# A change to a kernel

A Trainium2 kernel in raw Bass. Each change is traced through the code before it is run; then its result is given, and at the end why.

## The inputs

From the reference program:

~~~python
D_MODEL = 1024
BATCH = 1
SEQ = 256
DEPTH = 1
A_HEADS = 8
A_HEAD_DIM = 64
A_WIDTH = A_HEADS * A_HEAD_DIM
DILATED_PATTERNS = ((128, 1), (512, 4), (2048, 16))
BAND_BLOCK = 128
B_HEADS = 4
QK_NOPE_DIM = 128
QK_ROPE_DIM = 64
QK_HEAD_DIM = QK_NOPE_DIM + QK_ROPE_DIM
V_HEAD_DIM = 128
Q_LORA_RANK = 256
KV_LORA_RANK = 256
B_WIDTH = B_HEADS * V_HEAD_DIM
ROPE_THETA = 10000.0
Q_BLOCK = 128
MIX_WIDTH = A_WIDTH + B_WIDTH
IN_PROJ_WIDTH = 3 * A_WIDTH + Q_LORA_RANK + KV_LORA_RANK + QK_ROPE_DIM
NUM_BUCKETS = 32
MAX_DISTANCE = 2048
N_EXPERTS = 32
TOP_K = 4
D_FF = D_MODEL
SWIGLU_LIMIT = 7.0
SWIGLU_ALPHA = 1.702
EXPERT_BLOCK = 256
RMS_EPS = 1e-6
kernel_name = 'hybrid_dilated_mla_moe_block'
_drawn_inputs = setup_inputs
def setup_inputs(seed: int = 0) -> dict:
    key = jax.random.key(seed)
    ks = jax.random.split(key, 20)
    f32 = jnp.float32
    def nrm(k, shape, scale):
        return jax.random.normal(k, shape, f32) * scale
    def gain(k, shape):
        return 1.0 + 0.02 * jax.random.normal(k, shape, f32)
    L = DEPTH
    return {
        'x': nrm(ks[0], (BATCH, SEQ, D_MODEL), 1.0),
        'attn_norm_g': gain(ks[1], (L, D_MODEL)),
        'w_in': nrm(ks[2], (L, D_MODEL, IN_PROJ_WIDTH), D_MODEL ** -0.5),
        'a_q_norm_g': gain(ks[3], (L, A_HEAD_DIM)),
        'a_k_norm_g': gain(ks[4], (L, A_HEAD_DIM)),
        'rel_bias': nrm(ks[5], (NUM_BUCKETS, A_HEADS), 0.5),
        'q_a_norm_g': gain(ks[6], (L, Q_LORA_RANK)),
        'w_q_b': nrm(ks[7], (L, Q_LORA_RANK, B_HEADS * QK_HEAD_DIM), Q_LORA_RANK ** -0.5),
        'kv_a_norm_g': gain(ks[8], (L, KV_LORA_RANK)),
        'w_kv_b': nrm(ks[9], (L, KV_LORA_RANK, B_HEADS * (QK_NOPE_DIM + V_HEAD_DIM)), KV_LORA_RANK ** -0.5),
        'b_q_norm_g': gain(ks[10], (L, QK_HEAD_DIM)),
        'b_k_norm_g': gain(ks[11], (L, QK_HEAD_DIM)),
        'w_out': nrm(ks[12], (L, MIX_WIDTH, D_MODEL), MIX_WIDTH ** -0.5),
        'ffn_norm_g': gain(ks[13], (L, D_MODEL)),
        'router_w': nrm(ks[14], (L, D_MODEL, N_EXPERTS), D_MODEL ** -0.5),
        'router_b': nrm(ks[15], (L, N_EXPERTS), 0.01),
        'w_gate_up': nrm(ks[16], (L, N_EXPERTS, D_MODEL, 2 * D_FF), D_MODEL ** -0.5),
        'b_gate_up': nrm(ks[17], (L, N_EXPERTS, 2 * D_FF), 0.02),
        'w_down': nrm(ks[18], (L, N_EXPERTS, D_FF, D_MODEL), D_FF ** -0.5),
        'b_down': nrm(ks[19], (L, N_EXPERTS, D_MODEL), 0.02),
    }
def setup_inputs(seed=0):
    import zlib
    import numpy as np
    out = dict(_drawn_inputs(seed))
    spreads = {}
    factors = {'attn_norm_g': 3.108,
     'a_q_norm_g': 2.935,
     'a_k_norm_g': 6.662,
     'q_a_norm_g': 4.427,
     'b_q_norm_g': 3.984,
     'b_k_norm_g': 4.424,
     'b_gate_up': 5.194,
     'b_down': 21.341,
     'kv_a_norm_g': 3.209,
     'ffn_norm_g': 2.863,
     'router_b': 10.185}
    for name, (base, spread) in spreads.items():
        noise = np.random.default_rng([zlib.crc32(name.encode()), seed]).standard_normal(out[name].shape)
        drawn = base * np.exp(spread * noise) if base else spread * noise
        out[name] = jnp.asarray(drawn.astype(out[name].dtype))
    for name, factor in factors.items():
        out[name] = (out[name] * factor).astype(out[name].dtype)
    return out
~~~

## The kernel

This version passes the check below. Parts that the changes do not touch are left out, as marked.

~~~python
from contextlib import ExitStack
import numpy as np
import concourse.bass as bass
from concourse import mybir
F32 = mybir.dt.float32
BF16 = mybir.dt.bfloat16
I32 = mybir.dt.int32
ALU = mybir.AluOpType
ACT = mybir.ActivationFunctionType
AX = mybir.AxisListType.X
P = 128
SEQ, D = 256, 1024
TT = SEQ // P
KD = D // P
HALF = 512
# ... lines 16 to 22 left out
EXPERTS, TOP_K, FF = 32, 4, 1024
LIMIT, ALPHA = 7.0, 1.702
EPS = 1e-6
BUCKETS, MAX_DIST = 32, 2048
NEG = -1e30
LOW = -3e38
SLOT = 64
# ... lines 30 to 33 left out
NCHUNK, DCHUNK = 4, 2
def constants():
    eye = np.eye(P, dtype=np.float32)
    iota = np.tile(np.arange(1, 65, dtype=np.float32), (P, 1))
    before = np.triu(np.ones((P, P), np.float32), 1)
# ... lines 39 to 42 left out
    ang = np.arange(SEQ, dtype=np.float32)[:, None] * inv[None, :]
# ... lines 44 to 52 left out
    half = BUCKETS // 2
    log_b = half + (np.log(df / half) / np.float32(np.log(MAX_DIST / half)) * half).astype(np.int32)
    bucket = np.where(d < half, np.maximum(d, 0), np.minimum(log_b, BUCKETS - 1))
# ... lines 56 to 62 left out
class Steps:
    def __init__(self, sem, names):
        self.sem, self.names, self.next = sem, list(names), 0
        assert len(set(self.names)) == len(self.names)
    def at(self, name):
        return self.names.index(name) + 1
    def done(self, name, instruction):
        assert self.names[self.next] == name, (self.names[self.next], name)
        self.next += 1
        instruction.then_inc(self.sem, 1)
def layer_kernel(nc, x, attn_norm_g, w_in, a_q_norm_g, a_k_norm_g, rel_bias, q_a_norm_g, w_q_b, kv_a_norm_g,
                 w_kv_b, b_q_norm_g, b_k_norm_g, w_out, ffn_norm_g, router_w, router_b, w_gate_up, b_gate_up,
                 w_down, b_down, c_all, c_rel, out):
    with ExitStack() as ctx:
        def sb(name, shape, dt=F32):
            return ctx.enter_context(nc.sbuf_tensor(name, shape, dt))
        def sem(name):
            return ctx.enter_context(nc.semaphore(name))
        ring = sb("ring", [P, 2 * KD * 2 * FF])
        dring = sb("dring", [P, 2 * KD * D])
        GU = [ring[:, b * KD * 2 * FF:(b + 1) * KD * 2 * FF].rearrange("p (k n) -> p k n", k=KD) for b in range(2)]
        DN = [dring[:, b * KD * D:(b + 1) * KD * D].rearrange("p (k n) -> p k n", k=KD) for b in range(2)]
        late = dring[:, KD * D:]
        xs = late[:, 4096:6144].rearrange("p (t n) -> p t n", t=TT)
        hn = sb("hn", [P, TT, D])
        work = sb("work", [P, 4352])
        ident = sb("ident", [P, P])[:, :]
        iota = sb("iota", [P, 64])[:, :]
        eye3 = sb("eye3", [P, EXPERTS])[:, :]
        b_gu = sb("b_gu", [P, HALF])[:, :]
# ... lines 93 to 97 left out
        onehot = sb("onehot", [P, 2, SLOT])
# ... lines 99 to 108 left out
        GT, y_flat, xe_flat, sel_flat, selG_flat, hT, gu_flat = (wcut(n) for n in (256, 1024, 1024, 256, 256, 512, 1024))
        assert w0 == 4352
        y_sb = y_flat.rearrange("p (h n) -> p h n", h=2)
        xeT = xe_flat.rearrange("p (k j) -> p k j", k=KD)
        sel = sel_flat.rearrange("p (t j) -> p t j", t=TT)
        selG = selG_flat.rearrange("p (t j) -> p t j", t=TT)
        g_sb, u_sb = gu_flat[:, 0:512], gu_flat[:, 512:1024]
        sqw = work[:, 0:1280]
        zeros = y_flat[:, 0:HALF]
# ... lines 118 to 121 left out
        hT_last = xe_flat[:, 0:512]
        w_router = hT[:, 0:256].rearrange("p (k e) -> p k e", k=KD)
        k_rot = hT[:, 256:384].rearrange("p (t r) -> p t r", t=TT)
        gq_rope, gk_rope = hT[:, 384:448], hT[:, 448:512]
        causal = gu_flat[:, 0:256]
        cos2 = gu_flat[:, 256:384].rearrange("p (t r) -> p t r", t=TT)
        sin2 = gu_flat[:, 384:512].rearrange("p (t r) -> p t r", t=TT)
        before, ones = gu_flat[:, 640:768], gu_flat[:, 768:896]
        row_id, expert_id = gu_flat[:, 896:897], gu_flat[:, 897:897 + EXPERTS]
# ... lines 131 to 148 left out
        qTa = tcut(4 * SEQ).rearrange("p (h t) -> p h t", h=4)
        kTa = tcut(4 * SEQ).rearrange("p (h t) -> p h t", h=4)
        qTn = tcut(4 * SEQ).rearrange("p (h t) -> p h t", h=4)
        kTn = tcut(4 * SEQ).rearrange("p (h t) -> p h t", h=4)
        qTr = tcut(4 * SEQ)[:, 0:2 * SEQ].rearrange("p (h t) -> p h t", h=2)
        kTr = tcut(4 * SEQ)[:, 0:2 * SEQ].rearrange("p (h t) -> p h t", h=2)
        bias_a = tcut(A_HEADS * SEQ).rearrange("p (h t) -> p h t", h=A_HEADS)
# ... lines 156 to 170 left out
        mixT = [late[:, 6144 + t * D:6144 + (t + 1) * D].rearrange("p (k t) -> p k t", k=KD) for t in range(TT)]
# ... lines 172 to 203 left out
        rel_pos = [rcut(TT) for _ in range(2)]
        slot_gate = [rcut(TT) for _ in range(2)]
        R = gu_flat
# ... lines 207 to 217 left out
        PAIR = 2 * SLOT
        FINE = 3
        y_out = ring[:, 0:2 * D].rearrange("p (t n) -> p t n", t=TT)
        bank = [ctx.enter_context(nc.psum_tensor(f"bank{i}", [P, HALF], F32)) for i in range(8)]
# ... lines 222 to 238 left out
        place_of = {(t, h): (n, j) for n, (t, hs) in heads_of.items() for j, h in enumerate(hs)}
# ... lines 240 to 247 left out
        ps_gate, ps_up, ps_a, ps_b = (bank[(len(jobs) + n) % 8] for n in range(4, 8))
        jobs += [(n, "dve", n if n[:4] != "rank" else f"posr{n[4]}") for n in tail]
        tail_done = ("oP00", "oP10", "hT00", "oP01", "hT10", "hT01", "oP11a", "lg0", "oP11b", "rank0", "oP11", "hT11", "lg1", "rank1")
        job_at = {n: i for i, (n, _, _) in enumerate(jobs)}
        def bank_of(name):
            return bank[bank_at[job_at[name]]]
        gate_of, up_of, down_of = (ps_gate, ps_a), (ps_up, ps_b), (ps_up, ps_a)
        y_acc = [[bank_of(f"oP{t}{h}") for h in range(2)] for t in range(TT)]
        pe_steps, dve_steps, act_steps, pool_steps = sem("pe_steps"), sem("dve_steps"), sem("act_steps"), sem("pool_steps")
        def first_home(k):
            ps, k0 = (ps_gate, 0) if k < 2 else (ps_a, 2) if k < 6 else (ps_b, 6)
            return ps, (k - k0) * PAIR
        PE = Steps(pe_steps, list(first_done) + [n for n, _, _ in jobs[:-len(tail)] if n not in first_done] + list(tail_done) + ["cnt", "cum", "gateT", "table"])
# ... lines 261 to 270 left out
        DVE = Steps(dve_steps,
                    ["busy", "gA", "xT00", "xT01", "rx0", "rel", "xT10", "xT11", "rx1", "rc0", "gB", "ga", "gb", "cT0", "rc1", "cT1"]
                    + [f"{n}{t}" for t in range(2) for n in ("sumq", "rq", "sumk", "addk", "rk", "sumA", "rAq", "rAk", "nscale", "kpe", "kscale")]
                    + [f"{n}{t}" for t in range(2) for n in ("tnq", "taq")]
                    + [f"s0h{h}" for h in range(0, 4)] + ["max00"] + [f"s0h{h}" for h in range(4, 8)] + ["max01"]
                    + [f"s0h{h}" for h in range(8, 12)] + ["max02"]
# ... lines 277 to 289 left out
        POOL = Steps(pool_steps,
                     ["half", "px0", "px1"]
                     + [f"{n}{t}" for t in range(2) for n in ("pc", "gk", "kc", "ks1", "ks2", "kadd")]
                     + [f"{n}{t}" for t in range(2) for n in ("gq", "qc", "qs1", "qs2", "qadd", "pq", "pk", "pa")]
                     + ["n00", "n01", "n02", "n10", "n11", "zero_G", "p20", "p21", "zero_y"])
        ld = {n: sem("ld_" + n) for n in ("x0", "x0b", "x1", "g_attn", "gains", "ident", "const", "wCK0", "wCK1", "wCK2", "wCK3", "wCK4", "wCK6", "wQ", "wV", "lora", "rel", "small", "wout0", "wout1",
                                          "bias_a", "b_gu", "b_dn", "gain_pk")}
        st_rev, st_bias = sem("st_rev"), sem("st_bias")
        st_out = sem("st_out")
        gu_loaded = [[sem(f"gu_loaded{b}{c}") for c in range(NCHUNK)] for b in range(2)]
        dn_loaded = [sem(f"dn_loaded{b}") for b in range(2)]
        gu_last = [[sem(f"gu_last{b}{c}") for c in range(NCHUNK)] for b in range(2)]
        gu_used, dn_used = sem("gu_used"), sem("dn_used")
        select_steps, sel_ready, onehot_ready = sem("select_steps"), sem("sel_ready"), sem("onehot_ready")
        xet_done, xet_ready = sem("xet_done"), sem("xet_ready")
        xet_first_done, xet_first_ready = sem("xet_first_done"), sem("xet_first_ready")
        gu_first, gu_half = sem("gu_first"), sem("gu_half")
        gt_done, gt_ready = sem("gt_done"), sem("gt_ready")
        gate_ready, up_ready, upgate_ready = sem("gate_ready"), sem("up_ready"), sem("upgate_ready")
# ... lines 309 to 316 stand in the diff
            return t[:, c * (KD // NCHUNK):(c + n) * (KD // NCHUNK), :]
        def gu_dram(e, c, n=1):
            w = w_gate_up[e] if isinstance(e, int) else w_gate_up[bass.ds(e, 1)].rearrange("a d f -> (a d) f")
            return w.rearrange("(p k) f -> p k f", k=KD)[:, c * (KD // NCHUNK):(c + n) * (KD // NCHUNK), :]
        def dn_whole(e):
            w = w_down[e] if isinstance(e, int) else w_down[bass.ds(e, 1)].rearrange("a d f -> (a d) f")
            return w.rearrange("(p k) f -> p k f", p=P)
        def dn_dram(e, c):
            return dn_whole(e)[:, c * (KD // DCHUNK):(c + 1) * (KD // DCHUNK), :]
        def dn_fill(b, c):
            return DN[b][:, c * (KD // DCHUNK):(c + 1) * (KD // DCHUNK), :]
        SLABS = ((0, 1), (1, 1), (2, 1), (3, 1), (4, 2), (6, 2))
        block = ctx.enter_context(nc.Block())
        @block.sync
        def _(sp):
            w_rows = w_in[0].rearrange("(k p) n -> p k n", p=P)
            w_out_rows = w_out[0].rearrange("(k p) n -> p k n", p=P)
            sp.dma_start(xs[:, 0, 0:HALF], x[0, 0:P, 0:HALF]).then_inc(ld["x0"], 16)
            sp.dma_start(xs[:, 0, HALF:D], x[0, 0:P, HALF:D]).then_inc(ld["x0b"], 16)
            for k, n in SLABS:
                sp.dma_start(w_ce[:, k:k + n], w_rows[:, k:k + n, C_COL:IN_W]).then_inc(ld[f"wCK{k}"], 16)
                sp.dma_start(w_k[:, k:k + n], w_rows[:, k:k + n, 512:1024]).then_inc(ld[f"wCK{k}"], 16)
                if k == 4:
                    sp.dma_start(xs[:, 1, :], x[0, P:SEQ, :]).then_inc(ld["x1"], 16)
            sp.dma_start(iota, c_all[:, P:P + 64]).then_inc(ld["const"], 16)
            sp.dma_start(eye3, c_all[:, P + 64:C_SMALL]).then_inc(ld["const"], 16)
            sp.dma_start(gu_flat[:, 0:C_ALL_W - C_SMALL], c_all[:, C_SMALL:]).then_inc(ld["const"], 16)
# ... lines 344 to 347 left out
            for j in range(4):
                sp.dma_start(b_raw[j * EXPERTS:(j + 1) * EXPERTS, :], b_gate_up[0][:, j * HALF:(j + 1) * HALF]).then_inc(ld["b_gu"], 16)
            sp.dma_start(w_out_sb[0], w_out_rows[:, :, 0:HALF]).then_inc(ld["wout0"], 16)
            sp.dma_start(w_out_sb[1], w_out_rows[:, :, HALF:D]).then_inc(ld["wout1"], 16)
# ... lines 352 to 365 left out
            def first_down(b, c, k0, n):
                sp.dma_start(dn_fill(b, c)[:, k0:k0 + n, :], dn_dram(b, c)[:, k0:k0 + n, :]).then_inc(dn_loaded[b], 16)
# ... lines 368 to 390 left out
            def fetch_first():
# ... lines 392 to 400 left out
                for n in range(2 * DCHUNK):
                    b, c = n // DCHUNK, n % DCHUNK
                    sp.wait_ge(dn_used, n + 1)
                    sp.dma_start(dn_fill(b, c), dn_dram(e[b], c)).then_inc(dn_loaded[b], 16)
            def fetch(i, fine):
                e = [expert(i * 2 + (b + 2)) for b in range(2)]
                m = 1 if fine else 2
                for b in range(2):
                    for c in range(0, NCHUNK, m):
                        sp.wait_ge(gu_used, i * (2 * NCHUNK) + (b * NCHUNK + c + m))
                        sp.dma_start(fill(GU[b], c, m), gu_dram(e[b], c, m)).then_inc(gu_loaded[b][c - c % 2], 16)
                for b in range(2):
                    if fine:
                        for c in range(DCHUNK):
                            sp.wait_ge(dn_used, i * (2 * DCHUNK) + (b * DCHUNK + c + 1))
                            sp.dma_start(dn_fill(b, c), dn_dram(e[b], c)).then_inc(dn_loaded[b], 16)
                    else:
                        sp.wait_ge(dn_used, i * (2 * DCHUNK) + (b + 1) * DCHUNK)
                        sp.dma_start(DN[b], dn_whole(e[b])).then_inc(dn_loaded[b], 16)
            def fetch_last(i):
                e = [expert(i * 2 + (b + 2)) for b in range(2)]
                for b in range(2):
# ... lines 423 to 433 stand in the diff
            sp.wait_ge(dve_steps, DVE.at("main_e"))
            with sp.Fori(1, FINE) as i:
                fetch(i, True)
# ... lines 437 to 447 stand in the diff
            def begin(name):
                n = job_at[name]
                last_here = [m for m in range(n) if bank_at[m] == bank_at[n]][-1:]
                for m in last_here:
                    _, engine, step = jobs[m]
                    if engine == "dve":
                        pe.wait_ge(dve_steps, DVE.at(step))
                    else:
                        pe.wait_ge(act_steps, ACTS.at(step))
                return bank_of(name)
            def keep_busy(columns):
                nc.tensor.matmul(bank[7][:, 0:columns], zeros[:, 0:P], zeros[:, 0:columns], start=True, stop=True)
            pe.wait_ge(dve_steps, DVE.at("busy"))
            keep_busy(HALF)
            keep_busy(3 * P)
            pe.wait_ge(ld["ident"], 16)
            pe.wait_ge(ld["g_attn"], 16)
            b = begin("gA")
            PE.done("gA", nc.tensor.transpose(b[:, 0:8], gr_a, ident[0:8, 0:8]))
            def turn_in(t):
                pe.wait_ge(ld[f"x{t}"], 16)
                for g in range(2):
# ... lines 470 to 472 left out
                    for j in range(4):
                        last = nc.tensor.transpose(b[:, j * P:(j + 1) * P], xs[:, t, (4 * g + j) * P:(4 * g + j + 1) * P], ident)
# ... lines 475 to 480 left out
            def latent(t):
                pe.wait_ge(dve_steps, DVE.at(f"cT{t}"))
                for name, k0, w, n0, n in (("qba", 0, wqb, 0, 384), ("qbb", 0, wqb, 384, 384), ("kva", 2, wkvb, 0, 512), ("kvb", 2, wkvb, 512, 512)):
                    b = begin(f"{name}{t}")
                    for k in range(2):
                        last = nc.tensor.matmul(b[:, 0:n], cT[:, k0 + k, t * P:(t + 1) * P], w[:, k, n0:n0 + n], start=k == 0, stop=k == 1)
# ... lines 487 to 496 left out
            def turn_latent(t):
                b = begin(f"cT{t}")
                pe.wait_ge(act_steps, ACTS.at(f"pE{t}"))
                for j in range(4):
                    last = nc.tensor.transpose(b[:, j * P:(j + 1) * P], pr[:, t, C_COL + j * P:C_COL + (j + 1) * P], ident)
# ... lines 502 to 514 left out
            for k0, n in SLABS:
                slab(1, k0, n, banks)
                if k0 == 3:
                    pe.wait_ge(ld["gains"], 16 * GAIN_DMAS)
                    b = begin("gB")
                    PE.done("gB", nc.tensor.transpose(b[:, 0:16], gr, ident[0:16, 0:16]))
# ... lines 521 to 531 left out
            def turn(name, blocks):
                b = begin(name)
                for j, src in enumerate(blocks):
                    last = nc.tensor.transpose(b[:, j * P:(j + 1) * P], src, ident)
# ... lines 536 to 547 left out
            def scores(t, even, odd):
# ... lines 549 to 553 left out
                for pair in zip(*(heads_of[n][1] for n in (even, odd))):
                    outs = [banks[place_of[t, h][0]][:, place_of[t, h][1] * nk:(place_of[t, h][1] + 1) * nk] for h in pair]
                    if pair[0] < A_HEADS:
                        for n, h, o in zip((even, odd), pair, outs):
                            r = slice(64 * (h % 2), 64 * (h % 2) + 64)
                            last[n] = nc.tensor.matmul(o, qTa[r, h // 2, t * P:(t + 1) * P], kTa[r, h // 2, 0:nk], start=True, stop=True)
                    else:
                        for h, o in zip(pair, outs):
                            nc.tensor.matmul(o, qTn[:, h - A_HEADS, t * P:(t + 1) * P], kTn[:, h - A_HEADS, 0:nk], start=True, stop=False)
                        for n, h, o in zip((even, odd), pair, outs):
                            g = h - A_HEADS
                            r = slice(64 * (g % 2), 64 * (g % 2) + 64)
# ... lines 566 to 575 left out
            for g in range(3):
                pe.wait_ge(pool_steps, POOL.at(f"n0{g}"))
# ... lines 578 to 627 left out
            def turn_x(t, g):
                pe.wait_ge(dve_steps, DVE.at(f"oP{t}{g}"))
                turn(f"hT{t}{g}", [xs[:, t, (4 * g + j) * P:(4 * g + j + 1) * P] for j in range(4)])
            def logits(t, ks, b):
                for k in ks:
                    if k % 4 == 0:
                        pe.wait_ge(dve_steps, DVE.at(f"hT{t}{k // 4}"))
# ... lines 635 to 656 left out
            def gather(blocks):
                for k in blocks:
                    o = (ps_a if k < KD // 2 else ps_b)[:, (k % 4) * PAIR:(k % 4 + 1) * PAIR]
# ... lines 660 to 662 left out
            def gather_first(blocks, t):
                for k in blocks:
                    ps, at = first_home(k)
                    last = nc.tensor.matmul(ps[:, at:at + PAIR], hn[:, t, k * P:(k + 1) * P], sel[:, t, :], start=False, stop=t == TT - 1,
                                            skip_group_check=True)
# ... lines 668 to 679 left out
            nc.tensor.matmul(ps_gate[:, 2 * PAIR:4 * PAIR], ident, hn[:, 0, 0:SEQ], start=False, stop=True, skip_group_check=True)
# ... lines 681 to 684 left out
            def scatter():
                for t in range(TT):
                    for h in range(2):
                        nc.tensor.matmul(y_acc[t][h][:, :], GT[:, t * P:(t + 1) * P], y_sb[:, h, :],
                                         start=False, stop=False, skip_group_check=True)
            def add_bias(b):
                for u, ps in enumerate((gate_of[b], up_of[b])):
                    for h in range(2):
                        rows = slice((2 * u + h) * EXPERTS, (2 * u + h + 1) * EXPERTS)
                        nc.tensor.matmul(ps[64 * h:64 * h + 64, :], onehot[rows, b, :], b_gu[rows, :], start=False, stop=False,
                                         tile_position=(rows.start, 64 * h))
            def half_columns(w, h):
                return w.rearrange("p (q h c) -> p q h c", h=2, c=4)[:, :, h, :]
            def gate_up_rows(b, rows):
                for k in rows:
                    for u, ps in enumerate((gate_of[b], up_of[b])):
                        for h in range(2):
                            last = nc.tensor.matmul(ps[64 * h:64 * h + 64, :], xeT[:, k, b * SLOT:(b + 1) * SLOT],
# ... lines 703 to 727 left out
            def turn_hidden(n):
                pe.wait_ge(h_ready, n + 1)
                for c in range(4):
                    last = nc.tensor.transpose(ps_gate[:, c * P:(c + 1) * P], g_sb[:, c * P:(c + 1) * P], ident)
                last.then_inc(t_done, 1)
            def place_rows(i):
                pe.wait_ge(sel_ready, i * 2 + 1)
                pe.wait_ge(up_ready, i * 2 + 2)
                for t in range(TT):
                    last = nc.tensor.transpose(ps_b[:, t * P:(t + 1) * P], selG[:, t, :], ident)
                last.then_inc(gt_done, 1)
            def down(b):
                for c in range(DCHUNK):
                    for k in range(4):
                        o = k * P + c * SLOT
                        for h in range(2):
                            last = nc.tensor.matmul(down_of[b][64 * h:64 * h + 64, :], hT[:, o:o + SLOT], DN[b][:, c * 4 + k, h * HALF:(h + 1) * HALF],
                                                    start=c == 0 and k == 0, stop=c == DCHUNK - 1 and k == 3)
                    last.then_inc(dn_used, 1)
            def down_both(i, dn_count):
# ... lines 748 to 752 left out
                pe.wait_ge(sel_ready, i * 2 + 2)
# ... lines 754 to 760 left out
            def first_pair():
# ... lines 762 to 777 left out
                for t in range(TT):
                    last = nc.tensor.transpose(gate_ps[:, t * P:(t + 1) * P], gate[:, t, :], ident)
# ... lines 780 to 792 left out
                place_rows(0)
                down_both(0, 64)
            def pair_of_experts(i, fine):
# ... lines 796 to 806 left out
                place_rows(i)
                down_both(i, i * 32 + 64 if fine else (i + 7) * 16)
            cnt_ps, cum_ps, table_ps = ps_b[0:EXPERTS, 0:1], ps_b[0:EXPERTS, 8:9], ps_b[:, 64:64 + 3 * MORE]
            gate_ps = ps_a[0:EXPERTS, 0:SEQ]
            pe.wait_ge(act_steps, ACTS.at("b_gu"))
            def last_pair(i):
                gate_up_last(i, 0, range(0, 2))
                pe.wait_ge(onehot_ready, i * 2 + 1)
                add_bias(0)
                gate_up_last(i, 0, range(2, 4))
                pe.wait_ge(y_ready, i * 2 + 1)
                scatter()
                gate_up_last(i, 1, range(0, 2))
                pe.wait_ge(onehot_ready, i * 2 + 2)
                add_bias(1)
# ... lines 822 to 846 stand in the diff
            turns_less = pe.value_load(turns[0:1, 0:1], min_val=EXPERTS // 2 - 1, max_val=(EXPERTS + MAX_MORE) // 2 - 1)
            with pe.Fori(1, FINE + 1) as i:
                pair_of_experts(i, True)
# ... lines 850 to 864 stand in the diff
                act.wait_ge(act_steps, ACTS.at(name))
            act.dma_start(ident, c_all[:, 0:P]).then_inc(ld["ident"], 16)
            act.dma_start(gr_a, attn_norm_g[0].rearrange("(k p) -> k p", p=P)).then_inc(ld["g_attn"], 16)
            def square_x(t):
                act.wait_ge(ld[f"x{t}"], 16)
                if t == 0:
                    act.wait_ge(ld["x0b"], 16)
                ACTS.done(f"sqx{t}", nc.scalar.activation(sq[:, 0:D], xs[:, t, :], ACT.Square, scale=float(D) ** -0.5, accum_out=r_x[:, t:t + 1]))
                own(f"sqx{t}")
            square_x(0)
            act.dma_start(rel_tab, c_rel[:, :]).then_inc(ld["rel"], 16)
            act.dma_start(rel_sb, rel_bias[:, :]).then_inc(ld["rel"], 16)
            for at, g, n in ((0, ffn_norm_g, 8), (8, q_a_norm_g, 2), (10, kv_a_norm_g, 2)):
                act.dma_start(gr[at:at + n, :], g[0].rearrange("(k p) -> k p", p=P)).then_inc(ld["gains"], 16)
            for at, g in ((12, a_q_norm_g), (13, a_k_norm_g)):
# ... lines 880 to 889 left out
            def scaled(name, o, n, r):
                act.wait_ge(pe_steps, PE.at(name))
                ACTS.done(name, nc.scalar.activation(o, bank_of(name)[:, 0:n], ACT.Copy, scale=r))
# ... lines 893 to 911 left out
            act.dma_start(bias_a, bass.AP(dram_bias, P - 1, [[A_HEADS * 384 - 1, P], [384, A_HEADS], [1, SEQ]])).then_inc(ld["bias_a"], 16)
# ... lines 913 to 934 left out
            def copied(name, o, i):
                act.wait_ge(pe_steps, PE.at(name))
                ACTS.done(name, nc.scalar.activation(o, i, ACT.Copy))
# ... lines 938 to 940 left out
            for t in range(TT):
                cols = slice(t * P, (t + 1) * P)
                copied(f"tnk{t}", kTn[:, :, cols], of(f"tnk{t}"))
                copied(f"trq{t}", qTr[:, :, cols], of(f"trq{t}", 2))
                copied(f"trk{t}", kTr[:, :, cols], of(f"trk{t}", 2))
                copied(f"tak{t}", kTa[:, :, cols], of(f"tak{t}"))
# ... lines 947 to 953 left out
            for g in range(3):
                copied(f"P0{g}", probT0[:, g * 512:(g + 1) * 512], bank_of(f"P0{g}")[:, :])
            exponentials(1, range(8, 12))
            scaled("pV1", pr[:, 1, 1024:1536], 512, r_x[:, 1:2])
            copied("vA0", mixT[0][:, 0:4, :], of("vA0"))
            for g in range(0, 6, 2):
                copied(f"P1{g}", probT1[g], bank_of(f"P1{g}")[:, :])
            copied("vA1", mixT[1][:, 0:4, :], of("vA1"))
            act.wait_ge(ld["b_gu"], 64)
            for u in range(2):
                for h in range(2):
                    for part in range(2):
                        rows = slice((2 * u + h) * EXPERTS, (2 * u + h + 1) * EXPERTS)
                        raw = b_raw[(2 * u + part) * EXPERTS:(2 * u + part + 1) * EXPERTS, :].rearrange("p (q h c) -> p q h c", h=2, c=4)
                        last = nc.scalar.activation(b_gu[rows, part * 256:(part + 1) * 256].rearrange("p (q c) -> p q c", c=4),
                                                    raw[:, :, h, :], ACT.Copy)
            ACTS.done("b_gu", last)
            act.dma_start(ffn_gain_pk[:, :], ffn_norm_g[0].rearrange("(p k) -> p k", k=KD)).then_inc(ld["gain_pk"], 16)
            def square(t, g):
                act.wait_ge(dve_steps, DVE.at(f"oP{t}{g}"))
                half = slice(g * HALF, (g + 1) * HALF)
                ACTS.done(f"sq2_{t}{g}", nc.scalar.activation(hn[:, t, half], xs[:, t, half], ACT.Square, scale=float(D) ** -0.5,
                                                              accum_out=ss_2[:, t, g:g + 1]))
            def normalise(t):
                own(f"sq2_{t}1")
                act.wait_ge(pool_steps, POOL.at(f"p2{t}"))
                ACTS.done(f"hn{t}", nc.scalar.activation(hn[:, t, :].rearrange("p (k q) -> p k q", k=KD), xs[:, t, :].rearrange("p (q k) -> p k q", k=KD),
                                                         ACT.Copy, scale=r_2[:, t:t + 1]))
# ... lines 982 to 996 left out
            nc.scalar.activation(GT[0:EXPERTS, :], ps_a[0:EXPERTS, 0:SEQ], ACT.Copy).then_inc(y_ready, 1)
# ... lines 998 to 1000 left out
            def turned_hidden(n, o):
                act.wait_ge(t_done, n + 1)
                nc.scalar.activation(o, ps_gate[:, :], ACT.Copy).then_inc(hT_ready, 1)
            def rows_placed(i):
                act.wait_ge(gt_done, i + 1)
                nc.scalar.activation(GT, ps_b[:, 0:SEQ], ACT.Copy).then_inc(gt_ready, 1)
            def expert_rows(b, n):
                act.wait_ge(dn_used, (n + 1) * DCHUNK)
                for h in range(2):
                    last = nc.scalar.activation(y_sb[64 * b:64 * b + 64, h, :], down_of[b][64 * h:64 * h + 64, :], ACT.Copy)
                last.then_inc(y_ready, 1)
            def pair_of_experts(i):
                sigmoid(0, i * 2)
                turned_hidden(i * 2, hT)
                sigmoid(1, i * 2 + 1)
                rows_placed(i)
                expert_rows(0, i * 2)
                turned_hidden(i * 2 + 1, hT)
                expert_rows(1, i * 2 + 1)
            def last_pair(i):
                sigmoid(0, i * 2)
                turned_hidden(i * 2, hT)
                sigmoid(1, i * 2 + 1)
# ... lines 1024 to 1037 stand in the diff
            with act.Fori(1, turns_less) as i:
                pair_of_experts(i)
            last_pair(turns_less)
        @block.vector
        def _(dve):
            V = nc.vector
            def own(name):
                dve.wait_ge(dve_steps, DVE.at(name))
            def ps(name, rows=P):
                dve.wait_ge(pe_steps, PE.at(name))
                return bank_of(name)[0:rows, :]
            def mean(name, r, add, times):
                DVE.done(name, V.tensor_scalar(r, r, add, times, ALU.add, ALU.mult))
            def with_gain(name, o, at, n=4):
                src = ps(name)[:, 0:512].rearrange("p (k t) -> p k t", k=4)
                g = gains[:, at:at + 4].unsqueeze(2).to_broadcast([P, 4, P])
                DVE.done(name, V.tensor_tensor(o, src, g, ALU.mult))
            DVE.done("busy", V.memset(zeros, 0.0))
            DVE.done("gA", V.tensor_copy(gains[:, 0:8], ps("gA")[:, 0:8]))
# ... lines 1057 to 1070 left out
            DVE.done("rel", V.tensor_tensor(rel_rev, ps("rel", A_HEADS)[:, 0:384], rel_tab[0:A_HEADS, 384:768], ALU.add))
# ... lines 1072 to 1074 left out
            DVE.done("gB", V.tensor_copy(gains[:, 8:24], ps("gB")[:, 0:16]))
# ... lines 1076 to 1107 left out
            for t in range(TT):
                cols = slice(t * P, (t + 1) * P)
                DVE.done(f"tnq{t}", V.tensor_scalar(qTn[:, :, cols], ps(f"tnq{t}").rearrange("p (h t) -> p h t", h=4), gain_b, None, ALU.mult))
                DVE.done(f"taq{t}", V.tensor_scalar(qTa[:, :, cols], ps(f"taq{t}").rearrange("p (h t) -> p h t", h=4), gain_a, None, ALU.mult))
            dve.wait_ge(ld["const"], 48)
            def masked(t, m):
                nk = (t + 1) * P
                for h in range(4 * m, 4 * m + 4):
                    n, j = place_of[t, h]
                    r = r_a[:, t, h:h + 1] if h < 8 else r_q[:, t, h - 8:h - 7]
                    add = bias_a[:, h, SEQ - nk:SEQ] if h < 8 else causal[:, SEQ - nk:SEQ]
                    DVE.done(f"s{t}h{h}", V.scalar_tensor_tensor(prob[t][:, h, :], ps(n)[:, j * nk:(j + 1) * nk], r, add, ALU.mult, ALU.add))
# ... lines 1120 to 1124 left out
            def weighted(g):
                p = prob[1][:, 2 * g:2 * g + 2, :]
                DVE.done(f"n1{g}", V.tensor_tensor(p, p, den[:, 1, 2 * g:2 * g + 2].unsqueeze(2).to_broadcast([P, 2, SEQ]), ALU.mult))
            def mixed(t):
                DVE.done(f"vB{t}", V.tensor_copy(mixT[t][:, 4:8, :], ps(f"vB{t}").rearrange("p (h t) -> p h t", h=4)))
# ... lines 1130 to 1145 left out
            for g in range(1, 6, 2):
                DVE.done(f"P1{g}", V.tensor_copy(probT1[g], ps(f"P1{g}")))
            mixed(1)
            def residual(t, g):
                part = xs[:, t, g * HALF:(g + 1) * HALF]
                DVE.done(f"oP{t}{g}", V.tensor_tensor(part, ps(f"oP{t}{g}"), part, ALU.add))
            def seed(t, g):
                own(f"oP{t}{g}")
                DVE.done(f"y_seed{t}{g}", V.tensor_copy(y_acc[t][g][:, :], xs[:, t, g * HALF:(g + 1) * HALF]))
# ... lines 1155 to 1157 left out
            def h2(t, g):
                with_gain(f"hT{t}{g}", h2T[t][:, 4 * g:4 * g + 4, :], 8 + 4 * g)
            def logits(t):
                src = ps(f"lg{t}")
# ... lines 1162 to 1174 left out
            def take_tokens():
                for k0, ps, n in ((0, ps_a, 1), (4, ps_b, 2)):
                    yield n
                    V.tensor_tensor(xeT[:, k0:k0 + 4, :], ps[:, :].rearrange("p (k j) -> p k j", k=4),
                                    ffn_gain_pk[:, k0:k0 + 4].unsqueeze(2).to_broadcast([P, 4, PAIR]), ALU.mult).then_inc(xet_ready, 1)
            def place(t):
                src = ps(f"rank{t}")
                DVE.done(f"posr{t}", V.scalar_tensor_tensor(pos[:, t, :], src[:, 0:EXPERTS], 1.0, mask[:, t, :], ALU.add, ALU.mult))
                own(f"posr{t}")
                for b in range(2):
                    last = V.tensor_scalar(sel[:, t, b * SLOT:(b + 1) * SLOT], iota, pos[:, t, b:b + 1], None, ALU.is_equal)
# ... lines 1186 to 1196 left out
            for n, b in enumerate((ps_a, ps_b)):
# ... lines 1198 to 1216 left out
            def first_tokens(k0, n, done):
                ps, o = first_home(k0)
                V.tensor_tensor(xeT[:, k0:k0 + n, :], ps[:, o:o + n * PAIR].rearrange("p (k j) -> p k j", k=n),
# ... lines 1220 to 1228 left out
            DVE.done("cnt", V.tensor_copy(cnt[0:E], ps_b[0:E, 0:1]))
            own("cnt")
            DVE.done("x1", V.tensor_scalar(extra[0:E], cnt[0:E], float(SLOT), None, ALU.is_gt))
            own("x1")
            DVE.done("x2", V.scalar_tensor_tensor(extra[0:E], cnt[0:E], 2.0 * SLOT, extra[0:E], ALU.is_gt, ALU.add))
            own("x2")
            DVE.done("x3", V.scalar_tensor_tensor(extra[0:E], cnt[0:E], 3.0 * SLOT, extra[0:E], ALU.is_gt, ALU.add))
# ... lines 1236 to 1245 left out
            DVE.done("cum", V.tensor_copy(cum[0:E], ps_b[0:E, 8:9]))
# ... lines 1247 to 1256 left out
            for t in range(TT):
                for b in range(2):
                    last = V.tensor_scalar(selG[:, t, b * SLOT:(b + 1) * SLOT], iota, pos[:, t, b:b + 1], gate[:, t, b:b + 1],
                                           ALU.is_equal, ALU.mult)
            last.then_inc(sel_ready, 1)
            dve.wait_ge(pe_steps, PE.at("table"))
            DVE.done("table", V.tensor_copy(table, ps_b[:, 64:64 + 3 * MORE]))
# ... lines 1264 to 1270 left out
            DVE.done("first_m", V.tensor_scalar(slot_first[:, EXPERTS:SLOTS], table[:, 0:MORE], -8.0 * SLOT, 8.0 * SLOT, ALU.mult, ALU.add))
            own("first_m")
            DVE.done("first", V.scalar_tensor_tensor(slot_first[:, EXPERTS:SLOTS], table[:, MORE:2 * MORE], float(SLOT), slot_first[:, EXPERTS:SLOTS], ALU.mult, ALU.add))
            def select():
                for t in range(TT):
                    for b in range(2):
                        last = V.tensor_scalar(sel[:, t, b * SLOT:(b + 1) * SLOT], iota, rel_pos[b][:, t:t + 1], None, ALU.is_equal)
                last.then_inc(sel_ready, 1)
                for t in range(TT):
                    for b in range(2):
                        last = V.tensor_scalar(selG[:, t, b * SLOT:(b + 1) * SLOT], iota, rel_pos[b][:, t:t + 1], slot_gate[b][:, t:t + 1],
                                               ALU.is_equal, ALU.mult)
                last.then_inc(sel_ready, 1)
            def hidden(b, n):
                dve.wait_ge(gu_used, (n + 1) * NCHUNK)
                V.tensor_scalar(g_sb, gate_of[b][:, :], LIMIT, None, ALU.min).then_inc(gate_ready, 1)
                V.tensor_scalar(u_sb, up_of[b][:, :], LIMIT, -LIMIT, ALU.min, ALU.max).then_inc(up_ready, 1)
                dve.wait_ge(gate_ready, n + 1)
                dve.wait_ge(up_ready, n + 1)
                V.scalar_tensor_tensor(u_sb, u_sb, 1.0, g_sb, ALU.add, ALU.mult).then_inc(upgate_ready, 1)
                dve.wait_ge(upgate_ready, n + 1)
                dve.wait_ge(sig_ready, n + 1)
                V.tensor_tensor(g_sb.rearrange("p (c q) -> p c q", c=4), gate_of[b][:, :].rearrange("p (q c) -> p c q", c=4),
                                u_sb.rearrange("p (q c) -> p c q", c=4), ALU.mult).then_inc(h_ready, 1)
            def pair_of_experts(i):
                for b in range(2):
                    hidden(b, i * 2 + b)
                dve.wait_ge(select_steps, (i + 1) * SEL_OPS)
                dve.wait_ge(gt_done, i + 1)
                select()
                for m in take_tokens():
                    dve.wait_ge(xet_done, (i + 1) * 2 + m)
            own("first")
            pair_of_experts(0)
            turns_less = dve.value_load(turns[0:1, 0:1], min_val=EXPERTS // 2 - 1, max_val=(EXPERTS + MAX_MORE) // 2 - 1)
            with dve.Fori(1, turns_less) as i:
                pair_of_experts(i)
# ... lines 1308 to 1321 stand in the diff
            def own(name):
                pool.wait_ge(pool_steps, POOL.at(name))
            def rotate(kind, t, o, scratch, cos, sin):
                POOL.done(f"{kind}c{t}", G.tensor_tensor(scratch[0], o, cos, ALU.mult))
                POOL.done(f"{kind}s1{t}", G.tensor_tensor(scratch[1][..., 0:32], o[..., 32:64], sin[..., 0:32], ALU.mult))
                POOL.done(f"{kind}s2{t}", G.tensor_tensor(scratch[1][..., 32:64], o[..., 0:32], sin[..., 32:64], ALU.mult))
                own(f"{kind}s2{t}")
                return G.tensor_tensor(o, scratch[0], scratch[1], ALU.add)
            def root(name, r, n, made):
                pool.wait_ge(dve_steps, DVE.at(made))
                POOL.done(name, G.tensor_tensor(r, r, minus_half[:, :].to_broadcast([P, n]), ALU.pow))
            POOL.done("half", G.memset(minus_half[:, :], -0.5))
            own("half")
            for t in range(TT):
                root(f"px{t}", r_x[:, t:t + 1], 1, f"rx{t}")
            pool.wait_ge(ld["const"], 48)
# ... lines 1338 to 1359 left out
            for b in range(2):
                G.tensor_copy(onehot[:, b, :], eye3[:, b:b + 1].to_broadcast([P, SLOT])).then_inc(onehot_ready, 1)
# ... lines 1362 to 1364 left out
            for g in range(3):
                weighted(f"n0{g}", prob[0][:, 4 * g:4 * g + 4, :], den[:, 0, 4 * g:4 * g + 4], [P, 4, P], "rden0")
            for g in range(2):
                weighted(f"n1{g}", prob[1][:, 2 * g:2 * g + 2, :], den[:, 1, 2 * g:2 * g + 2], [P, 2, SEQ], "rden10")
            pool.wait_ge(pe_steps, PE.at("vB1"))
            POOL.done("zero_G", G.memset(GT, 0.0))
# ... lines 1371 to 1384 left out
            def pair_of_experts(i):
                for b in range(2):
                    select(b, i * 2 + (b + 2))
                for b in range(2):
                    e = slot_expert(i * 2 + (b + 2))
                    pool.wait_ge(gu_used, i * (2 * NCHUNK) + (b + 1) * NCHUNK)
                    G.tensor_copy(onehot[:, b, :], eye3[:, bass.ds(e, 1)].to_broadcast([P, SLOT])).then_inc(onehot_ready, 1)
# ... lines 1392 to 1394 left out
            with pool.Fori(1, turns_less) as i:
                pool.wait_ge(sel_ready, i * 2 + 1)
# ... lines 1397 to 1399 left out
def kernel(**inputs):
# ... lines 1401 to 1411 left out
    args.append(nc.dram_tensor("out_0_dram", (1, SEQ, D), _mybir.dt.float32, kind="ExternalOutput").ap())
    for i, name in enumerate(_INS):
# ... lines 1414 to 1418 left out
~~~

## The check

Each version is built for the chip and then run in the instruction-level simulator with its race detector on. The run must end, and the outputs must be finite and agree with the reference within bounds. A version can fail by a data race, a semaphore race, a deadlock, NaN or inf, wrong values, a read of memory that it has not written, or a refusal by the build. The simulator fills memory that was never written with NaN and refuses most reads of bytes that still belong to an earlier tile.

## Change 1, to the kernel above

~~~diff
--- before.py
+++ after.py
@@ -309,8 +309,11 @@
         sig_ready, h_ready = sem("sig_ready"), sem("h_ready")
         t_done, hT_ready = sem("t_done"), sem("hT_ready")
         y_ready, y_final, out_ready = sem("y_ready"), sem("y_final"), sem("out_ready")
-        dn_last, y_last0, y_last1, out_dve = sem("dn_last"), sem("y_last0"), sem("y_last1"), sem("out_dve")
-        LAST_DOWN = tuple((0, r, 2) for r in range(0, KD, 2)) + ((1, 0, 2), (1, 2, 2)) + tuple((1, r, 1) for r in range(4, KD))
+        dn_last, y_act, y_dve, out_dve = sem("dn_last"), sem("y_act"), sem("y_dve"), sem("out_dve")
+        LAST_DOWN = tuple((0, r, None) for r in range(0, KD, 2)) + ((1, 0, None),) + tuple((1, r, h) for h in range(2) for r in range(2, KD, 2))
+        QUARTER = HALF // 2
+        y_end = gu_flat.rearrange("p (h n) -> p h n", h=2)
+        end_bank = (ps_a, ps_b)
         dn_last_loaded = [sem(f"dn_last_loaded{n}") for n in range(len(LAST_DOWN))]
         SEL_OPS = 4
         def fill(t, c, n=1):
@@ -423,11 +426,13 @@
                     for c in range(NCHUNK):
                         sp.wait_ge(gu_used, i * (2 * NCHUNK) + (b * NCHUNK + c + 1))
                         sp.dma_start(fill(GU[b], c), gu_dram(e[b], c)).then_inc(gu_last[b][c], 16)
-                for n, (b, r, rows) in enumerate(LAST_DOWN):
-                    c, k = r // 4, r % 4
-                    if k == 0:
-                        sp.wait_ge(dn_used, i * (2 * DCHUNK) + b * DCHUNK + c + 1)
-                    sp.dma_start(dn_fill(b, c)[:, k:k + rows, :], dn_dram(e[b], c)[:, k:k + rows, :]).then_inc(dn_last_loaded[n], 16)
+                for n, (b, r, h) in enumerate(LAST_DOWN):
+                    cols = slice(0, D) if h is None else slice(h * HALF, (h + 1) * HALF)
+                    if r % 4 == 0:
+                        sp.wait_ge(dn_used, i * (2 * DCHUNK) + b * DCHUNK + r // 4 + 1)
+                    elif (b, r, h) == (1, 2, 1):
+                        sp.wait_ge(dn_used, i * (2 * DCHUNK) + 2 * DCHUNK)
+                    sp.dma_start(DN[b][:, r:r + 2, cols], dn_whole(e[b])[:, r:r + 2, cols]).then_inc(dn_last_loaded[n], 16)
             fetch_first()
             sp.wait_ge(dve_steps, DVE.at("turns_less"))
             turns_fetch = sp.value_load(turns[0:1, 1:2], min_val=EXPERTS // 2 - 2, max_val=(EXPERTS + MAX_MORE) // 2 - 2)
@@ -437,11 +442,11 @@
             with sp.Fori(FINE, turns_fetch) as i:
                 fetch(i, False)
             fetch_last(turns_fetch)
+            sp.wait_ge(out_ready, 1)
+            sp.dma_start(out[0, 0:P, 0:HALF], y_out[:, 0, 0:HALF]).then_inc(st_out, 16)
             for h in range(2):
-                for t in range(TT):
-                    sp.wait_ge(out_dve if h == 0 else out_ready, t + 1)
-                    half = slice(h * HALF, (h + 1) * HALF)
-                    sp.dma_start(out[0, t * P:(t + 1) * P, half], y_out[:, t, half]).then_inc(st_out, 16)
+                sp.wait_ge(out_dve, 1 + 2 * h)
+                sp.dma_start(out[0, P:SEQ, h * HALF:(h + 1) * HALF], y_out[:, 1, h * HALF:(h + 1) * HALF]).then_inc(st_out, 16)
             sp.wait_ge(st_out, 16 * 2 * TT)
         @block.tensor
         def _(pe):
@@ -822,25 +827,67 @@
                 turn_hidden(i * 2)
                 gate_up_last(i, 1, range(2, 4))
                 pe.wait_ge(hT_ready, i * 2 + 1)
-                down_last(0, range(0, 6), ps_up, hT)
+                down_last(range(0, 6))
                 turn_hidden(i * 2 + 1)
-                place_rows(i)
-                down_last(0, range(6, 8), ps_up, hT)
+                place_last(i)
+                down_last(range(6, 8))
                 pe.wait_ge(gt_ready, i + 1)
                 pe.wait_ge(hT_ready, i * 2 + 2)
-                down_last(1, range(0, 8), ps_b, hT_last)
-            def down_last(b, rows, ps, h_sb):
+                for h in range(2):
+                    down_end(0, h)
+                    down_end(1, h)
+                pe.wait_ge(y_act, 1)
+                pe.wait_ge(y_dve, 1)
+                for h in range(2):
+                    add_rows(0, y_sb, h, slice(0, HALF), False)
+                for r in range(2, KD):
+                    down_end(r, 0)
+                for r in range(2, 6):
+                    down_end(r, 1)
+                for q in range(2):
+                    pe.wait_ge(y_act, 2 + q)
+                    pe.wait_ge(y_dve, 2 + q)
+                    add_rows(1, y_end, 0, slice(q * QUARTER, (q + 1) * QUARTER), True).then_inc(y_final, 1)
+                for r in range(6, KD):
+                    down_end(r, 1)
+                for q in range(2):
+                    pe.wait_ge(y_act, 4 + q)
+                    pe.wait_ge(y_dve, 4 + q)
+                    add_rows(1, y_end, 1, slice(q * QUARTER, (q + 1) * QUARTER), True).then_inc(y_final, 1)
+            def last_piece(b, r, h):
+                pe.wait_ge(dn_last_loaded[LAST_DOWN.index((b, r, h))], 16)
+            def down_last(rows):
                 for r in rows:
-                    c, k = r // 4, r % 4
-                    for n, (piece_b, piece_r, _) in enumerate(LAST_DOWN):
-                        if (piece_b, piece_r) == (b, r):
-                            pe.wait_ge(dn_last_loaded[n], 16)
-                    o = k * P + c * SLOT
+                    if r % 2 == 0:
+                        last_piece(0, r, None)
+                    o = (r % 4) * P + (r // 4) * SLOT
                     for h in range(2):
-                        last = nc.tensor.matmul(ps[64 * h:64 * h + 64, :], h_sb[:, o:o + SLOT], DN[b][:, r, h * HALF:(h + 1) * HALF],
+                        last = nc.tensor.matmul(ps_up[64 * h:64 * h + 64, :], hT[:, o:o + SLOT], DN[0][:, r, h * HALF:(h + 1) * HALF],
                                                 start=r == 0, stop=r == KD - 1)
                 if rows[-1] == KD - 1:
                     last.then_inc(dn_last, 1)
+            def down_end(r, h):
+                if r % 2 == 0:
+                    last_piece(1, r, h if r >= 2 else None)
+                o = (r % 4) * P + (r // 4) * SLOT
+                for q in range(2):
+                    n0 = h * HALF + q * QUARTER
+                    last = nc.tensor.matmul(end_bank[h][64 * q:64 * q + 64, 0:QUARTER], hT_last[:, o:o + SLOT], DN[1][:, r, n0:n0 + QUARTER],
+                                            start=r == 0, stop=r == KD - 1)
+                if r == KD - 1:
+                    last.then_inc(dn_last, 1)
+            def place_last(i):
+                pe.wait_ge(sel_ready, i * 2 + 1)
+                pe.wait_ge(up_ready, i * 2 + 2)
+                for b in range(2):
+                    for t in range(TT):
+                        last = nc.tensor.matmul(ps_b[64 * t:64 * t + 64, b * P:(b + 1) * P], selG[:, t, b * SLOT:(b + 1) * SLOT], ident, start=True, stop=True)
+                last.then_inc(gt_done, 1)
+            def add_rows(b, y, h, cols, stop):
+                for t in range(TT):
+                    last = nc.tensor.matmul(y_acc[t][h][:, cols], GT[64 * t:64 * t + 64, b * P:(b + 1) * P], y[64 * t:64 * t + 64, h, cols],
+                                            start=False, stop=stop, skip_group_check=True)
+                return last
             first_pair()
             pe.wait_ge(gu_half, 16 * NCHUNK)
             pe.wait_ge(dve_steps, DVE.at("turns_less"))
@@ -850,15 +897,6 @@
             with pe.Fori(FINE + 1, turns_less) as i:
                 pair_of_experts(i, False)
             last_pair(turns_less)
-            for h, copied in ((0, y_last0), (1, y_last1)):
-                for q in range(2):
-                    pe.wait_ge(copied, 2 + q)
-                    cols = slice(q * 256, (q + 1) * 256)
-                    for t in range(TT):
-                        last = nc.tensor.matmul(y_acc[t][h][:, cols], GT[:, t * P:(t + 1) * P], y_sb[:, h, cols],
-                                                start=False, stop=True, skip_group_check=True)
-                        if q == 1:
-                            last.then_inc(y_final, 1)
         @block.scalar
         def _(act):
             def own(name):
@@ -1024,14 +1062,23 @@
                 turned_hidden(i * 2 + 1, hT_last)
                 rows_placed(i)
                 act.wait_ge(dn_last, 1)
-                nc.scalar.activation(y_sb[0:64, 0, :], ps_up[0:64, :], ACT.Copy).then_inc(y_last0, 1)
-                act.wait_ge(dn_last, 2)
+                for c in range(2):
+                    last = nc.scalar.activation(y_sb[64 * c:64 * c + 64, 0, :], ps_up[0:64, :], ACT.Copy)
+                last.then_inc(y_act, 1)
+                for h in range(2):
+                    act.wait_ge(dn_last, 2 + h)
+                    for q in range(2):
+                        nc.scalar.activation(y_end[0:64, h, q * QUARTER:(q + 1) * QUARTER], end_bank[h][64 * q:64 * q + 64, 0:QUARTER],
+                                             ACT.Copy).then_inc(y_act, 1)
+                    if h == 0:
+                        act.wait_ge(y_final, 2)
+                        nc.scalar.activation(y_out[:, 0, 0:HALF], y_acc[0][0][:, :], ACT.Copy).then_inc(out_ready, 1)
                 for q in range(2):
-                    cols = slice(q * 256, (q + 1) * 256)
-                    nc.scalar.activation(y_sb[64:128, 0, cols], ps_b[0:64, cols], ACT.Copy).then_inc(y_last0, 1)
-                for t in range(TT):
-                    act.wait_ge(y_final, TT + t + 1)
-                    nc.scalar.activation(y_out[:, t, HALF:D], y_acc[t][1][:, :], ACT.Copy).then_inc(out_ready, 1)
+                    cols = slice(q * QUARTER, (q + 1) * QUARTER)
+                    act.wait_ge(y_final, 3 + q)
+                    nc.scalar.activation(y_out[:, 0, HALF:D][:, cols], y_acc[0][1][:, cols], ACT.Copy).then_inc(out_ready, 1)
+                act.wait_ge(out_ready, 3)
+                act.dma_start(out[0, 0:P, HALF:D], y_out[:, 0, HALF:D]).then_inc(st_out, 16)
             pair_of_experts(0)
             act.wait_ge(dve_steps, DVE.at("turns_less"))
             turns_less = act.value_load(turns[0:1, 0:1], min_val=EXPERTS // 2 - 1, max_val=(EXPERTS + MAX_MORE) // 2 - 1)
@@ -1308,14 +1355,20 @@
             for b in range(2):
                 hidden(b, turns_less * 2 + b)
             dve.wait_ge(dn_last, 1)
-            V.tensor_copy(y_sb[0:64, 1, :], ps_up[64:128, :]).then_inc(y_last1, 1)
-            dve.wait_ge(dn_last, 2)
+            for c in range(2):
+                last = V.tensor_copy(y_sb[64 * c:64 * c + 64, 1, :], ps_up[64:128, :])
+            last.then_inc(y_dve, 1)
+            for h in range(2):
+                dve.wait_ge(dn_last, 2 + h)
+                for q in range(2):
+                    V.tensor_copy(y_end[64:128, h, q * QUARTER:(q + 1) * QUARTER], end_bank[h][64 * q:64 * q + 64, 0:QUARTER]).then_inc(y_dve, 1)
+                if h == 0:
+                    dve.wait_ge(y_final, 2)
+                    V.tensor_copy(y_out[:, 1, 0:HALF], y_acc[1][0][:, :]).then_inc(out_dve, 1)
             for q in range(2):
-                cols = slice(q * 256, (q + 1) * 256)
-                V.tensor_copy(y_sb[64:128, 1, cols], ps_b[64:128, cols]).then_inc(y_last1, 1)
-            for t in range(TT):
-                dve.wait_ge(y_final, t + 1)
-                V.tensor_copy(y_out[:, t, 0:HALF], y_acc[t][0][:, :]).then_inc(out_dve, 1)
+                cols = slice(q * QUARTER, (q + 1) * QUARTER)
+                dve.wait_ge(y_final, 3 + q)
+                V.tensor_copy(y_out[:, 1, HALF:D][:, cols], y_acc[1][1][:, cols]).then_inc(out_dve, 1)
         @block.gpsimd
         def _(pool):
             G = nc.gpsimd
~~~

### Trace

1. The diff, in order.
 - Semaphores: `y_last0`, `y_last1` become `y_act`, `y_dve`. `LAST_DOWN` gets 11 pieces. `y_end` is laid over `gu_flat`, and `end_bank` is `(ps_a, ps_b)`.
 - Sync: the last weight pieces are fetched by row pair and, for b=1 and r>=2, by column half. Stores are regrouped.
 - Tensor: the end of `last_pair` is rewritten with `down_end`, `place_last` and `add_rows`. The old tail loop is removed.
 - Scalar: copies into `y_sb` and `y_end`, copies into `y_out`, and one store.
 - Vector: the mirror of the scalar copies.

2. Are all weight pieces fetched once and only after their space is free? The pieces are (0,0),(0,2),(0,4),(0,6), then (1,0,None), then (1,2..6,0), then (1,2..6,1). With base i*4 the waits are `dn_used` +1 at (0,0), +2 at (0,4), +3 at (1,0), +4 at (1,4,0), and +4 again at (1,2,1) and (1,4,1). Rows 2 and 3 of b=1 belong to chunk 0, which +3 covers. `last_piece(1, r, h if r >= 2 else None)` names an existing tuple each time. Each piece has its own semaphore and one DMA of 16. All rows and columns of `DN[1]` are covered.

3. Layout of `place_last`. Operand `selG[:, t, b*64:...]` is [128 tokens, 64 slots] and `ident` is the moving operand, so rows 64t..64t+63 and columns b*128.. of `ps_b` hold slots by tokens. The second start for b=1 clears bits in the same quadrants but not data, and nothing accumulates there. `ps_b` was the up bank of b=1; `pe.wait_ge(up_ready, i * 2 + 2)` covers its read by Vector. `rows_placed` copies 256 columns to `GT`.

4. Does `add_rows` match that? For each t it takes `GT[64t:64t+64, b*P:...]` and `y[64t:64t+64, h, cols]`, so y must hold the same expert in both partition halves. Scalar writes `y_sb` half 0 for c=0,1 and Vector writes half 1 for c=0,1. For `y_end`, Scalar fills partitions 0..63 and Vector fills 64..127. The values are the right ones. t=0 and t=1 use different row tiles but different `y_acc` banks, so the rule about row tiles in one bank is kept.

5. `down_end`: bank h, partitions 64q.., 256 columns, from weight columns h*512+q*256. Start is at r=0 in each quadrant pair and the sum runs r=0..7. Interleaving with the other bank or with `add_rows(0, ...)` shares no zero region. `ps_a` was the gate bank of b=1; `hT_ready` i*2+2 follows `h_ready`, which follows its last read. `ps_b` as the copy source for `GT` is closed by `gt_ready` i+1.

6. Is `gu_flat` free for `y_end`? `g_sb` was last read by `turn_hidden(i*2+1)` on Tensor, finished before `hT_ready` i*2+2, hence before `dn_last` 2. `u_sb` was read before `h_ready`. `hT_last` lies in `xe_flat`, not in `gu_flat`. `y_sb` and the old `GT` were read by `scatter`, which precedes `dn_last` 1 and `gt_done` in Tensor's order, and matmuls complete in order.

7. Semaphore counts. `dn_last`: 1 from `down_last`, 2 from (7,0), 3 from (7,1). `y_act` and `y_dve`: 1, then 2,3, then 4,5. `y_final`: 1,2,3,4. Tensor's waits are 1, 2, 3, 4, 5. Scalar waits for `y_final` 2 before `dn_last` 3; Tensor raises `y_final` 2 before it runs (6,1) and (7,1), and needs `y_act` 3 and `y_dve` 3 for that, so no cycle forms. `out_ready` reaches 3 and `out_dve` reaches 3; sync waits 1, then 1 and 3. `st_out` gets three DMAs from sync and one from Scalar, 64 in all, equal to `16 * 2 * TT`.

8. Question: do two engines meet in one PSUM bank? At `dn_last` 1 Scalar reads `ps_up[0:64]` and Vector reads `ps_up[64:128]`; those are different quadrants. At `dn_last` 2 both are released. Scalar reads `end_bank[0][0:64, 0:256]`, and Vector also reads `end_bank[0][64 * q:64 * q + 64, 0:QUARTER]` with q=0, the same bytes. Both then take q=1, and both repeat on `ps_b` at `dn_last` 3. No semaphore runs between them. The Trainium skill's page on PSUM says that ScalarE and VectorE in one bank and 32-partition quadrant at once raise a collision, reads against reads included. The removed code read `ps_b[0:64]` on Scalar and `ps_b[64:128]` on Vector, so it kept apart here.

9. Question: may Tensor write a bank that is being read? For h=0, Scalar and Vector wait for `y_final` 2, after both quarters; nothing writes `y_acc[t][0]` afterwards. For h=1 they wait only `y_final, 3 + q`. With q=0, `y_final` 3 follows the write of columns 0..255 of `y_acc[0][1]` and `y_acc[1][1]`. Scalar then reads `y_acc[0][1][:, 0:256]` and Vector `y_acc[1][1][:, 0:256]`. Tensor's next gate is `y_act` 5 and `y_dve` 5, which both engines raised before their `y_final` 3 wait, so Tensor immediately writes columns 256..511 of the same two banks. All four quadrants are shared and nothing orders the pair. The columns are disjoint, but the same PSUM page says to guard by bank and quadrant, not by address. The removed code raised `y_final` only at `q == 1`, after the whole bank was written.

10. `y_out` over `GU[0]`: every gate and up matmul precedes `dn_last`, so that space is free. Store sources are ordered by `out_ready` 1 and 3 and `out_dve`. Operand shapes are legal: 64-row copies start at 0 or 64, and PSUM stays off GpSimd. The value of `i` in `last_pair` is `turns_less`, as before.

11. Weighing. Values, counts and lifetimes hold. Two unordered bank sharings stand: Scalar and Vector reading the same quadrant of `end_bank[h]` (met first), and Tensor writing the second quarter of `y_acc[t][1]` while the first is read. The former is released by one semaphore on both engines, so overlap is near certain. A detector that looks only at bytes would miss both, which is the remaining chance of a pass. The forecast is a PSUM bank conflict.

Verdict before the run: it fails with a data race (chance of passing: 30 in 100).

### Result

The version failed with a data race.

~~~text
PsumBankConflict: PSUM bank conflict (core 0): Activation READ(bank4) and the earlier DVE READ(bank4) both use PSUM bank 4, partitions 0-31, and nothing orders them: the earlier instruction is DVE instruction #438 and engine Activation is only synchronized with DVE instructions through #437.
Prior Instruction I-2588 : DVE TensorCopy wait:S[dn_last]>=2 out=[dt.float32@work_set+281856:[[4352, 64], [1, 256]]] in=[dt.float32@bank4_set:[[512, 64], [1, 256]]]  update:S[y_dve]++1
Current Instruction I-2145 : ACT Activation wait:S[dn_last]>=2 out=[dt.float32@work_set+3328:[[4352, 64], [1, 256]]] in=[dt.float32@bank4_set:[[512, 64], [1, 256]], 0, 1, 0] func=ActivationFunctionType.Copy  update:S[y_act]++1
~~~

## Trying a fix

Step 8 found it: DVE #438 (I-2588) and Activation I-2145, both released by `dn_last` 2, read bank4 at h=0, q=0 for `work_set` offsets 281856 and 3328. The reads need an order; step 9's overlap on `y_acc[t][1]` needs the whole-bank wait.

~~~diff
--- before.py
+++ after.py
@@ -1076,5 +1076,5 @@
                 for q in range(2):
                     cols = slice(q * QUARTER, (q + 1) * QUARTER)
-                    act.wait_ge(y_final, 3 + q)
+                    act.wait_ge(y_final, 4)
                     nc.scalar.activation(y_out[:, 0, HALF:D][:, cols], y_acc[0][1][:, cols], ACT.Copy).then_inc(out_ready, 1)
                 act.wait_ge(out_ready, 3)
@@ -1362,4 +1362,5 @@
                 dve.wait_ge(dn_last, 2 + h)
                 for q in range(2):
+                    dve.wait_ge(y_act, 2 + 2 * h + q)
                     V.tensor_copy(y_end[64:128, h, q * QUARTER:(q + 1) * QUARTER], end_bank[h][64 * q:64 * q + 64, 0:QUARTER]).then_inc(y_dve, 1)
                 if h == 0:
@@ -1368,5 +1369,5 @@
             for q in range(2):
                 cols = slice(q * QUARTER, (q + 1) * QUARTER)
-                dve.wait_ge(y_final, 3 + q)
+                dve.wait_ge(y_final, 4)
                 V.tensor_copy(y_out[:, 1, HALF:D][:, cols], y_acc[1][1][:, cols]).then_inc(out_dve, 1)
         @block.gpsimd
~~~

Vector now reads each quadrant pair after Scalar's copy of it, on `y_act` 2, 3, 4 and 5, while Scalar may be only in the other pair or another bank. Waiting for `y_final` 4 puts both readers after the last write. Tensor's gates for it need only copies made earlier, so no cycle forms and no count changes. The remaining risk is a later fault in the tail that the first stop hid. Chance of passing: 87 in 100.

The patched version passed the check.

The run confirms that the patched version builds, ends and agrees with the reference; it was not run on a chip. Both overlaps are cured by order: the `y_act` wait and the `y_final` 4 waits. No run tested either alone. Given up are the simultaneous copies of one `end_bank` quadrant pair (Vector may still copy one pair while Scalar copies the next) and the `y_acc[t][1]` readout during Tensor's last quarter, so the column split of that readout no longer serves an early start. The printed code shows no further place to mend.

## Why change 1 failed

The deciding rule is the message's, and the skill's PSUM page states it too: two engines may not be unordered in one bank and 32-partition quadrant, reads against reads included, whatever the columns. Before the change, the partition split kept the two readers apart, and raising `y_final` only at `q == 1`, once for each bank, kept them off a bank still being written.

On a chip the harm comes when the reads overlap, which one shared semaphore makes likely (not run): the page reports error status 1004 and mostly wrong data for colliding readers.

The trace in hindsight. Step 8 decided it, and the message bears it out for h=0. The same conflict at `dn_last` 3 on `ps_b` follows from the code, but no run shows it.

Step 9's conflict also stands in the printed code, and no message reached it. The patched version mends both places in one patch, so its pass does not show whether the check would have reported step 9's pair.

The result settles step 11's doubt about a detector that looks only at bytes for two readers: the message speaks of bank and partitions. Step 4's separate `y_acc` banks rest on the left-out bank assignment, and step 11's "near certain" overlap is an estimate.

To carry over. When a change re-divides PSUM evacuation between ScalarE and VectorE, list for each released moment the bank and 32-partition quadrants that each engine touches. Reads of one such quadrant by two engines need an order. Where a bank is written in column pieces, each read by another engine needs an order with every write to the same quadrants, whatever its columns; holding the readers until the last piece is one way.
